# Two-layer conditioned transformer backbone with feed-forward blocks and three sequence mixers

A Trainium2 kernel in Tile, and a series of changes to it. Each change is traced through the code, then its result is given.

The kernel keeps the activations `x` in SBUF as 8 chunks of 128 features by 512 tokens and runs two layers of `ffn`, `mixers`, `ffn`, then a final norm. Each dense product splits both operands into a rounded high part and a remainder and accumulates three matmuls per chunk in PSUM tiles of tag `p`, which has eight slots of one bank each. `norm_mod` is a generator that writes the normalised pair `h` for one token class in stages, so that its steps sit between matmuls of the other class. `Beside` holds further generators, such as `ada`, `rope` and the attention heads, and `tick()` advances them by a fraction of a step per group of matmuls. TensorE runs in the order in which the code issues it, while the framework derives the semaphores and gives out the slots from the recorded reads and writes.

## The inputs

The reference program's inputs, by name, type and shape:

~~~text
x: float32 [1, 256, 1024]
c: float32 [1, 1024]
ctx: float32 [1, 256, 1024]
c_ctx: float32 [1024]
w_ada: float32 [2, 1024, 9216]
b_ada: float32 [2, 9216]
norm_g: float32 [2, 3, 1024]
ffn_w1: float32 [2, 2, 1024, 5632]
ffn_w2: float32 [2, 2, 2816, 1024]
w_in: float32 [2, 1024, 8208]
ml_conv_w: float32 [2, 3, 1024]
ml_conv_b: float32 [2, 1024]
ml_gate_b: float32 [2, 16]
ml_norm_g: float32 [2, 512]
df_lambda: float32 [2, 4, 64]
df_norm_g: float32 [2, 512]
na_rel_bias: float32 [2, 8, 15, 31]
w_branch: float32 [2, 3, 512, 1024]
w_out: float32 [2, 1024, 1024]
final_g: float32 [1024]
~~~

## The kernel

This version passes the check below.

~~~python
import math
from contextlib import ExitStack
import numpy as np
import concourse.bass as bass
import concourse.tile as tile
from concourse import mybir
from concourse._compat import with_exitstack
F32 = mybir.dt.float32
F32R = mybir.dt.float32r
AF = mybir.ActivationFunctionType
ALU = mybir.AluOpType
AX = mybir.AxisListType
P = 128
D = 1024
KC = D // P
L = 2
FF = 2816
NF = FF // P
NCTX = 256
NLAT = 256
T = NCTX + NLAT
NT = T // P
EPS = 1e-6
HML = 4
HDF = 4
HNA = 8
SLICES = (slice(0, NCTX), slice(NCTX, T))
W2CUT = (0, 8, 15, 22)
TILE_G = 52
MASKED = -1.0e30
class Beside:
    def __init__(self):
        self.now = []
    def add(self, gen, steps, ticks):
        self.now.append([gen, steps / max(ticks, 1), 0.0])
    def tick(self):
        for e in list(self.now):
            e[2] += e[1]
            while e[2] >= 1.0:
                e[2] -= 1.0
                if next(e[0], "end") == "end":
                    self.now.remove(e)
                    break
    def drain(self, gen=None):
        for e in list(self.now):
            if gen is None or e[0] is gen:
                for _ in e[0]:
                    pass
                self.now.remove(e)
@with_exitstack
def tile_backbone(ctx: ExitStack, tc: tile.TileContext, I, out: bass.AP):
    nc = tc.nc
    mm = nc.tensor.matmul
    ctx.enter_context(tc.manual_schedule(engines={mybir.EngineType.PE}))
    cp = ctx.enter_context(tc.tile_pool(name="cp", bufs=1))
    wp = ctx.enter_context(tc.tile_pool(name="wp", bufs=3))
    hp = ctx.enter_context(tc.tile_pool(name="hp", bufs=1))
    np_ = ctx.enter_context(tc.tile_pool(name="np", bufs=2))
    ps = ctx.enter_context(tc.tile_pool(name="ps", bufs=8, space=bass.MemoryType.PSUM))
    beside = Beside()
    tick = beside.tick
    def psum():
        return ps.tile([P, 512], F32, tag="p", name="p")
    def const(name, shape, eng=None):
        t = cp.tile(shape, F32, name="c_" + name)
        (eng or nc.scalar).dma_start(out=t, in_=I[name])
        return t
    cT = const("cT", [P, KC, 2])
    b_ada = const("b_ada", [P, L, 9, KC])
    norm_g = const("norm_g", [P, L, 3, KC])
    ident = const("ident", [P, P])
    x = cp.tile([P, KC, T], F32, name="x")
    for dt in range(KC):
        nc.scalar.dma_start(out=x[:, dt, :], in_=I["xT"][:, dt, :])
    final_g = const("final_g", [P, KC])
    ones = cp.tile([P, P], F32, name="ones")
    nc.gpsimd.memset(ones, 1.0)
    half = cp.tile([P, 8], F32, name="half")
    nc.gpsimd.memset(half, -0.5)
    modT = [cp.tile([P, 9, 2, KC], F32, name=f"modT{l}") for l in range(L)]
    amod = [cp.tile([P, 3, 2, KC], F32, name=f"amod{l}") for l in range(L)]
    gmod = [cp.tile([P, 3, 2, KC], F32, name=f"gmod{l}") for l in range(L)]
    sc = cp.tile([P, KC, 32], F32, name="sc")
    nc.gpsimd.memset(sc, 0.0)
    th = cp.tile([P, KC, 2], F32, name="cth")
    nc.scalar.activation(th, cT, AF.Tanh, scale=0.5)
    nc.vector.scalar_tensor_tensor(th, th, 1.0, cT, ALU.add, ALU.mult)
    nc.vector.tensor_scalar_mul(sc[:, :, 0:2], th, 0.5)
    def ada(l, mods):
        for mod in mods:
            pa = psum()
            for kc in range(KC):
                raw = wp.tile([P, 1024], F32, tag="raw", name="raw", bufs=4)
                nc.sync.dma_start(out=raw, in_=I["w_ada"][l, kc * P:(kc + 1) * P, mod * D:(mod + 1) * D])
                for j in range(4):
                    mm(pa[32 * j:32 * j + 32, 0:256], sc[:, kc, :], raw[:, j * 256:(j + 1) * 256],
                       start=kc == 0, stop=kc == KC - 1)
                yield
            rows = np_.tile([P, 256], F32, tag="rows", name="rows", bufs=1)
            nc.scalar.copy(rows, pa[:, 0:256])
            yield
            pt = psum()
            for q in range(2):
                nc.tensor.transpose(pt[:, q * P:(q + 1) * P], rows[:, q * P:(q + 1) * P], ident)
            v = pt[:, 0:256].rearrange("p (q j c) -> p j q c", q=2, j=4)
            for cls in range(2):
                nc.vector.tensor_tensor(
                    modT[l][:, mod, cls, :].rearrange("p (j q) -> p j q", j=4), v[:, :, :, cls],
                    b_ada[:, l, mod, :].rearrange("p (j q) -> p j q", j=4), ALU.add)
            which, what = divmod(mod, 3)
            if what == 1:
                for cls in range(2):
                    nc.vector.scalar_tensor_tensor(amod[l][:, which, cls, :], modT[l][:, mod, cls, :], 1.0,
                                                   norm_g[:, l, which, :], ALU.add, ALU.mult)
            elif what == 2:
                nc.vector.tensor_scalar_mul(gmod[l][:, which], modT[l][:, mod], 0.5 if which == 1 else 0.25)
    def split(hi, lo, src):
        nc.scalar.copy(hi, src)
        nc.vector.tensor_sub(lo, src, hi.bitcast(F32))
    def weights(src, n=1024, extra=None):
        raw = wp.tile([P, 1024], F32, tag="raw", name="raw", bufs=4)
        nc.sync.dma_start(out=raw[:, :n], in_=src)
        hi = (extra or wp).tile([P, 1024], F32R, tag="whi", name="whi")
        lo = (extra or wp).tile([P, 1024], F32R, tag="wlo", name="wlo")
        split(hi[:, :n], lo[:, :n], raw[:, :n])
        return hi, lo
    def three(dst, w, wat, a, aat, start, stop):
        mm(dst, w[0][:, wat], a[1][:, aat[0], aat[1]], start=start, stop=False)
        mm(dst, w[0][:, wat], a[0][:, aat[0], aat[1]], start=False, stop=False)
        mm(dst, w[1][:, wat], a[0][:, aat[0], aat[1]], start=False, stop=stop)
    def dense(pt, w, k0, a, at, first, last, n=KC):
        for k in range(n):
            three(pt[:, at], w, slice(k * P, (k + 1) * P), a, (k0 + k, at), first and k == 0, last and k == n - 1)
            tick()
    def split_pair(name):
        return (hp.tile([P, KC, T], F32R, tag="hhi", name="hhi"),
                hp.tile([P, KC, T], F32R, tag="hlo", name="hlo"))
    ssq = cp.tile([P, T], F32, name="ssq")
    def square_sum(dt, cs):
        if dt == 0:
            nc.scalar.activation(ssq[:, cs], x[:, dt, cs], AF.Square)
            return
        sq = np_.tile([P, 256], F32, tag="sq", name="sq", bufs=2)
        nc.scalar.activation(sq, x[:, dt, cs], AF.Square)
        nc.vector.tensor_tensor(ssq[:, cs], ssq[:, cs], sq, ALU.add)
    def rstd_rows(cs):
        n = (cs.stop - cs.start) // P
        p1 = psum()
        for t in range(n):
            mm(p1[:, t:t + 1], ssq[:, cs.start + t * P:cs.start + (t + 1) * P], ones[:, 0:1], start=True, stop=True)
        r = np_.tile([P, 4], F32, tag="r", name="r")
        nc.vector.tensor_scalar(r[:, :n], p1[:, :n], 1.0 / D, EPS, ALU.mult, ALU.add)
        nc.gpsimd.tensor_tensor(r[:, :n], r[:, :n], half[:, :n], ALU.pow)
        dg = np_.tile([P, 2, P], F32, tag="dg", name="dg", bufs=1)
        yield
        p2 = psum()
        for t in range(n):
            nc.vector.tensor_scalar_mul(dg[:, t, :], ident, r[:, t:t + 1])
            mm(p2[:, t * P:(t + 1) * P], ones, dg[:, t, :], start=True, stop=True)
        yield p2
    def norm_mod(l, which, h, cls):
        cs = SLICES[cls]
        rows = rstd_rows(cs)
        yield next(rows)
        rb = next(rows)
        yield
        for kc in range(KC):
            u = np_.tile([P, 256], F32, tag="u", name="u")
            shift = modT[l][:, 3 * which, cls, kc:kc + 1]
            nc.vector.scalar_tensor_tensor(u, x[:, kc, cs], amod[l][:, which, cls, kc:kc + 1], rb[:, 0:256],
                                           ALU.mult, ALU.mult)
            nc.scalar.activation(h[0][:, kc, cs], u, AF.Identity, bias=shift)
            nc.vector.scalar_tensor_tensor(h[1][:, kc, cs], u, shift, h[0][:, kc, cs].bitcast(F32),
                                           ALU.add, ALU.subtract)
        yield
    def residual(l, which, dt, pt, cls, nxt):
        cs = SLICES[cls]
        nc.vector.scalar_tensor_tensor(x[:, dt, cs], pt[:, cs], gmod[l][:, which, cls, dt:dt + 1],
                                       x[:, dt, cs], ALU.mult, ALU.add)
        if nxt:
            square_sum(dt, cs)
    def norm_begin(l, which, h, before):
        g, g1 = norm_mod(l, which, h, 0), norm_mod(l, which, h, 1)
        if before is None:
            vec = ada(l, (3 * which,))
            for f in (g, g1, vec, vec, vec, vec, g, g1):
                next(f)
            for _ in vec:
                pass
            next(g)
            next(g1)
            return g1
        before(0)
        next(g)
        before(1)
        next(g)
        next(g)
        before(2)
        return g1
    stack = {}
    def open_pool(name):
        e = stack["pool"] = ExitStack()
        return e.enter_context(tc.tile_pool(name=name, bufs=1, reuse_waits="tile"))
    def close_pool():
        stack.pop("pool").close()
    def ffn(l, i, classes, out_classes_next, before=None):
        which = 2 * i
        cs = slice(SLICES[classes[0]].start, SLICES[classes[-1]].stop)
        both = len(classes) == 2
        h = split_pair("h")
        w1 = I["w1"][l, i]
        w2 = I["w2"][l, i]
        gen = None
        if both:
            gen = norm_begin(l, which, h, before)
        else:
            for _ in norm_mod(l, which, h, classes[0]):
                pass
        pool = open_pool(f"ff{l}{i}")
        ghi = pool.tile([P, NF, T], F32R, name="ghi")
        glo = pool.tile([P, NF, T], F32R, name="glo")
        def act(j, pa, pb):
            g = pool.tile([P, T], F32, tag="g", name="g", bufs=1)[:, cs]
            nc.scalar.activation(g, pa[:, cs], AF.Tanh, scale=0.5)
            nc.vector.scalar_tensor_tensor(g, g, 1.0, pa[:, cs], ALU.add, ALU.mult)
            nc.vector.tensor_tensor(g, g, pb[:, cs], ALU.mult)
            split(ghi[:, j, cs], glo[:, j, cs], g)
        def w1_unit(k, extra=None):
            return weights(w1[k], extra=extra)
        if both:
            ws = [w1_unit(k, pool if k == 3 else None) for k in range(4)]
            pts = [psum() for _ in range(4)]
            for cls in (0, 1):
                at = SLICES[cls]
                for k in (0, 2):
                    for kc in range(KC):
                        for n in (k, k + 1):
                            three(pts[n][:, at], ws[n], slice(kc * P, (kc + 1) * P), h, (kc, at), kc == 0, kc == KC - 1)
                            tick()
                        if cls == 0 and k == 0 and kc in (3, KC - 1):
                            next(gen, None)
                    if cls == 0 and k == 0:
                        next(gen, None)
                    if cls == 1:
                        act(k // 2, pts[k], pts[k + 1])
        for j in range(2 if both else 0, NF):
            pts = []
            for k in (2 * j, 2 * j + 1):
                w = w1_unit(k)
                pts.append(psum())
                dense(pts[-1], w, 0, h, cs, True, True)
            act(j, *pts)
        g = (ghi, glo)
        cuts = list(zip(W2CUT, W2CUT[1:]))
        def unit(dt, u, extra=None):
            a, b = cuts[u]
            return weights(w2[dt][:, a * P:b * P], (b - a) * P, extra)
        def run(pt, w, u, at):
            a, b = cuts[u]
            dense(pt, w, a, g, at, a == 0, b == NF, b - a)
        def whole(dt):
            pt = psum()
            for u in range(len(cuts)):
                run(pt, unit(dt, u), u, cs)
            for cls in classes:
                residual(l, which, dt, pt, cls, cls in out_classes_next)
        if not both:
            for dt in range(KC):
                whole(dt)
            close_pool()
            return None
        for dt in range(KC - 2):
            whole(dt)
        p6, p6t, p7 = psum(), psum(), psum()
        for u in range(2):
            w = unit(6, u)
            run(p6, w, u, SLICES[0])
            run(p6t, w, u, SLICES[1])
        w6 = unit(6, 2, pool)
        c, t = SLICES
        run(p6, w6, 2, c)
        residual(l, which, 6, p6, 0, 0 in out_classes_next)
        w7 = [unit(7, u) for u in range(3)]
        for u in range(3):
            run(p7, w7[u], u, c)
        residual(l, which, 7, p7, 0, 0 in out_classes_next)
        def end(k):
            if k == 0:
                run(p6t, w6, 2, t)
                residual(l, which, 6, p6t, 1, 1 in out_classes_next)
            elif k == 1:
                run(p7, w7[0], 0, t)
                run(p7, w7[1], 1, t)
            else:
                run(p7, w7[2], 2, t)
                residual(l, which, 7, p7, 1, 1 in out_classes_next)
                close_pool()
        return end
    def mixers(l, before):
        full = l < L - 1
        c0 = 0 if full else NCTX
        qc = slice(c0, T)
        nq = T - c0
        qts = range(c0 // P, NT)
        lam_init = 0.8 - 0.6 * math.exp(-0.3 * l)
        allc = slice(0, T)
        wf = I["wf"][l]
        wv = I["wv"][l]
        h = split_pair("h")
        gen = norm_begin(l, 1, h, before)
        mp = open_pool(f"mx{l}")
        def small(shape, tag, bufs=2):
            return mp.tile(shape, F32, tag=tag, name=tag, bufs=bufs)
        def t2k(name):
            return mp.tile([P, T], F32, tag="t2k", name=name, bufs=17)
        def loaded(name, shape, src):
            t = mp.tile(shape, F32, name=name)
            nc.scalar.dma_start(out=t, in_=src)
            return t
        gb = loaded("gb", [P, 1], I["gate_b"][:, l:l + 1])
        cw = loaded("cw", [P, 2 * HML, 3], I["conv_w"][l])
        cb = loaded("cb", [P, 2 * HML], I["conv_b"][l])
        mg = loaded("mg", [P, 4], I["ml_g"][l])
        dfg = loaded("dfg", [P, 4], I["df_g"][l])
        def proj(tile_i, cs):
            w = weights(wf[tile_i])
            pt = psum()
            dense(pt, w, 0, h, cs, True, True)
            return pt
        def v_part(pts, w, u, ts):
            for k2 in range(2):
                kc = 2 * u + k2
                wat = slice(k2 * 512, (k2 + 1) * 512)
                for t in ts:
                    at = slice(t * P, (t + 1) * P)
                    mm(pts[t], h[0][:, kc, at], w[1][:, wat], start=kc == 0, stop=False)
                    mm(pts[t], h[0][:, kc, at], w[0][:, wat], start=False, stop=False)
                    mm(pts[t], h[1][:, kc, at], w[0][:, wat], start=False, stop=kc == KC - 1)
                    tick()
        def proj_v(vi):
            pts = [psum() for _ in range(NT)]
            for u in range(4):
                v_part(pts, weights(wv[vi, u]), u, range(NT))
            return pts
        def v_tile(name, ones_too=False):
            v = mp.tile([P, NT, HML, 132], F32, tag="v", name=name, bufs=2)
            if ones_too:
                nc.gpsimd.memset(v[:, :, :, 128:132], 1.0)
            return v
        def pow_rstd(ss, n):
            nc.vector.tensor_scalar(ss, ss, 1.0 / n, EPS, ALU.mult, ALU.add)
            nc.gpsimd.tensor_tensor(ss, ss, half[:, 0:4], ALU.pow)
        def transposed(tiles):
            pt = psum()
            for k, a in enumerate(tiles):
                nc.tensor.transpose(pt[:, k * P:(k + 1) * P], a, ident)
            return pt
        def spread(products, aux=None, steps=1, ticks=1):
            if aux:
                beside.add(aux, steps, ticks)
            for f in products:
                f()
            if aux:
                beside.drain(aux)
        ysum = mp.tile([P, KC, T], F32, name="ysum")
        def gate(i, dt, tag="tg"):
            pg = proj(28 + i * KC + dt, qc)
            t = t2k("tg2") if tag == "t2k" else mp.tile([P, T], F32, tag="tg", name="tg", bufs=2)
            nc.scalar.activation(t[:, qc], pg[:, qc], AF.Tanh, scale=0.5)
            return t
        def branch(i, d2, oT, tgs, y=None):
            w = weights(I["wb"][l, i, d2])
            for k2 in range(2):
                dt = 2 * d2 + k2
                tg = tgs[k2]
                pt = psum()
                for k in range(4):
                    three(pt[:, qc], w, slice((4 * k2 + k) * P, (4 * k2 + k + 1) * P), oT, (k, qc), k == 0, k == 3)
                    tick()
                if i == 0:
                    nc.vector.scalar_tensor_tensor(ysum[:, dt, qc], tg[:, qc], 1.0, pt[:, qc], ALU.add, ALU.mult)
                else:
                    nc.vector.scalar_tensor_tensor(tg[:, qc], tg[:, qc], 1.0, pt[:, qc], ALU.add, ALU.mult)
                    nc.vector.tensor_tensor(ysum[:, dt, qc], ysum[:, dt, qc], tg[:, qc], ALU.add)
                if y:
                    split(y[0][:, dt, qc], y[1][:, dt, qc], ysum[:, dt, qc])
        def merge(i, d2, oT):
            branch(i, d2, oT[0], [gate(i, 2 * d2 + k2) for k2 in range(2)])
        def out_pair():
            return (mp.tile([P, 4, T], F32R, tag="ohi", name="ohi", bufs=1),
                    mp.tile([P, 4, T], F32R, tag="olo", name="olo", bufs=1))
        v1 = v_tile("v1", True)
        pv1 = [psum() for _ in range(NT)]
        pg = psum()
        wv0, wv1 = weights(wv[0, 0]), weights(wv[0, 1])
        wg = weights(wf[TILE_G])
        v_part(pv1, wv0, 0, (0, 1))
        next(gen)
        v_part(pv1, wv1, 1, (0, 1))
        next(gen)
        next(gen)
        dense(pg, wg, 0, h, SLICES[0], True, True)
        v_part(pv1, wv0, 0, (2, 3))
        v_part(pv1, wv1, 1, (2, 3))
        dense(pg, wg, 0, h, SLICES[1], True, True)
        z = t2k("z")
        nc.vector.tensor_scalar_add(z, pg, gb)
        for u in (2, 3):
            v_part(pv1, weights(wv[0, u]), u, range(NT))
        for t, pt in enumerate(pv1):
            nc.scalar.copy(v1[:, t, :, 0:128], pt.rearrange("p (h e) -> p h e", h=HML))
        e = t2k("e")
        nc.scalar.activation(e[0:64], z[0:64], AF.Abs)
        nc.scalar.activation(e[0:64], e[0:64], AF.Exp, scale=-1.0)
        nc.scalar.activation(e[0:64], e[0:64], AF.Ln, bias=1.0)
        lf = t2k("lf")
        nc.vector.scalar_tensor_tensor(lf[0:64], z[0:64], 0.0, e[0:64], ALU.min, ALU.subtract)
        def rev(a):
            return a.rearrange("p (s t) -> p s t", s=2)[:, :, ::-1]
        def fwd(a):
            return a.rearrange("p (s t) -> p s t", s=2)
        s0, si = t2k("s0"), t2k("si")
        nc.vector.tensor_copy(s0[0:32], lf[0:32])
        nc.vector.tensor_copy(fwd(s0[32:64]), rev(lf[32:64]))
        nc.vector.tensor_copy(si[0:32], z[64:96])
        nc.vector.tensor_copy(fwd(si[32:64]), rev(z[96:128]))
        def scan(a, op):
            b = t2k("scan")
            d = 1
            while d < T:
                nc.vector.tensor_copy(b[0:64, 0:d], a[0:64, 0:d])
                nc.vector.tensor_tensor(b[0:64, d:T], a[0:64, d:T], a[0:64, 0:T - d], op)
                a, b = b, (a if d > 1 else t2k("scan2"))
                d *= 2
            return a
        bc = scan(s0, ALU.add)
        gs = t2k("gs")
        nc.vector.tensor_sub(gs[0:64], si[0:64], bc[0:64])
        cm = scan(gs, ALU.max)
        ms = t2k("ms")
        nc.vector.tensor_scalar_max(ms[0:64], cm[0:64], 0.0)
        zt = t2k("zt")
        mt = mp.tile([64, T], F32, name="mt")
        nc.vector.tensor_copy(zt[0:32], gs[0:32])
        nc.vector.tensor_copy(fwd(zt[32:64]), rev(gs[32:64]))
        nc.vector.tensor_copy(mt[0:32], ms[0:32])
        nc.vector.tensor_copy(fwd(mt[32:64]), rev(ms[32:64]))
        nc.vector.tensor_tensor(zt[64:96], bc[0:32], ms[0:32], ALU.add)
        nc.vector.tensor_tensor(fwd(zt[96:128]), rev(bc[32:64]), rev(ms[32:64]), ALU.add)
        ztT = mp.tile([P, NT, 4, HML], F32, name="ztT")
        em = mp.tile([P, NT, 2, HML], F32, name="em")
        def gates_done():
            pz = transposed([zt[:, t * P:(t + 1) * P] for t in range(NT)])
            nc.vector.tensor_copy(ztT, pz.rearrange("p (t g c) -> p t g c", t=NT, g=4)[:, :, :, 0:HML])
            nc.scalar.activation(em, ztT[:, :, 2:4, :], AF.Exp, scale=-1.0)
        nc.vector.tensor_scalar_mul(mg, mg, 0.5)
        nc.vector.tensor_scalar_mul(dfg, dfg, 1.0 - lam_init)
        def conv_silu(pt, ti, cs):
            nseg = (cs.stop - cs.start) // 256
            src = pt[:, cs].rearrange("p (s t) -> p s t", s=nseg)
            y = t2k("y")
            yv = y[:, cs].rearrange("p (s t) -> p s t", s=nseg)
            nc.vector.tensor_scalar(yv, src, cw[:, ti, 1:2], cb[:, ti:ti + 1], ALU.mult, ALU.add)
            nc.vector.scalar_tensor_tensor(yv[:, :, 1:256], src[:, :, 0:255], cw[:, ti, 0:1], yv[:, :, 1:256],
                                           ALU.mult, ALU.add)
            nc.vector.scalar_tensor_tensor(yv[:, :, 0:255], src[:, :, 1:256], cw[:, ti, 2:3], yv[:, :, 0:255],
                                           ALU.mult, ALU.add)
            t = t2k("yt")
            nc.scalar.activation(t[:, cs], y[:, cs], AF.Tanh, scale=0.5)
            nc.vector.scalar_tensor_tensor(y[:, cs], t[:, cs], 1.0, y[:, cs], ALU.add, ALU.mult)
            return y
        qk = {}
        def ml_qk(hd):
            qk[hd] = (conv_silu(proj(hd, qc), hd, qc), conv_silu(proj(4 + hd, allc), 4 + hd, allc))
        reach = {}
        for a in range(NT):
            reach[0, a] = [b for b in range(NT) if b >= a and b in qts]
            reach[1, a] = [b for b in range(NT) if b in qts and
                           ((a < 2 and (b >= 2 or b <= a)) or (a >= 2 and 2 <= b <= a))]
        hs = {b: mp.tile([P, HML, P], F32, tag="hs", name="hs", bufs=4) for b in qts}
        hss = {b: mp.tile([P, 4], F32, tag="hss", name="hss", bufs=4) for b in qts}
        qscale = 0.25 * 128 ** -0.5
        def in_runs(bs):
            runs = []
            for b in bs:
                if runs and runs[-1][1] == b:
                    runs[-1][1] = b + 1
                else:
                    runs.append([b, b + 1])
            return [slice(b0 * P, b1 * P) for b0, b1 in runs]
        def ml_head(hd):
            q, k = qk.pop(hd)
            pm = []
            for dr in range(2):
                pn = psum()
                r = 32 * dr + hd
                mm(pn[:, qc], nident[0:64, r:r + 1].to_broadcast([64, P]), mt[:, qc], start=True, stop=True)
                nm = t2k("nm")
                nc.scalar.copy(nm[:, qc], pn[:, qc])
                pm.append(nm)
                yield
            yield
            yield
            pw = {}
            for a in range(NT):
                at = slice(a * P, (a + 1) * P)
                rs = slice(c0, T) if a < 2 else slice(NCTX, T)
                pS = psum()
                mm(pS[:, rs], k[:, at], q[:, rs], start=True, stop=True)
                for dr in range(2):
                    bs = reach[dr, a]
                    if not bs:
                        continue
                    w = t2k("w")
                    gcol = ztT[:, a, dr, hd:hd + 1]
                    if a in bs:
                        nc.vector.scalar_tensor_tensor(w[:, at], pm[dr][:, at], gcol, tri[:, dr, :], ALU.add, ALU.add)
                        nc.scalar.activation(w[:, at], w[:, at], AF.Exp)
                    for bb in in_runs([b for b in bs if b != a]):
                        nc.scalar.activation(w[:, bb], pm[dr][:, bb], AF.Exp, bias=gcol)
                    for bb in in_runs(bs):
                        nc.vector.scalar_tensor_tensor(w[:, bb], pS[:, bb], qscale, w[:, bb], ALU.mult, ALU.mult)
                    pw[dr, a] = w
                yield
            yield
            for b in qts:
                bb = slice(b * P, (b + 1) * P)
                pv = psum()
                for dr in range(2):
                    ks = [a for a in range(NT) if b in reach[dr, a]]
                    for a in ks:
                        mm(pv[:, 256 * dr:256 * dr + 130], pw[dr, a][:, bb], v1[:, a, hd, 0:130],
                           start=a == ks[0], stop=a == ks[-1])
                den = small([P, 2], "den", 4)
                nc.vector.tensor_copy(den, pv.rearrange("p (d c) -> p d c", d=2)[:, :, 128])
                nc.vector.scalar_tensor_tensor(den, den, -1.0, den, ALU.mult, ALU.max)
                nc.vector.tensor_tensor(den, den, em[:, b, :, hd], ALU.max)
                nc.vector.reciprocal(den, den)
                nc.vector.tensor_scalar_mul(hs[b][:, hd, :], pv[:, 0:128], den[:, 0:1])
                nc.vector.scalar_tensor_tensor(hs[b][:, hd, :], pv[:, 256:384], den[:, 1:2], hs[b][:, hd, :],
                                               ALU.mult, ALU.add)
                junk = small([P, P], "junk", 1)
                nc.scalar.activation(junk, hs[b][:, hd, :], AF.Square, accum_out=hss[b][:, hd:hd + 1])
                yield
        def normed(hs, hss):
            for b in qts:
                pow_rstd(hss[b], P)
                nc.vector.tensor_tensor(hs[b], hs[b], hss[b].unsqueeze(2).to_broadcast([P, HML, P]), ALU.mult)
        def ml_out(hd, oT):
            po = proj(8 + hd, qc)
            to = t2k("to")
            nc.scalar.activation(to[:, qc], po[:, qc], AF.Tanh, scale=0.5)
            pt = transposed([hs[b][:, hd, :] for b in qts])
            v = t2k("ov")[:, qc]
            nc.vector.tensor_scalar_mul(v, pt[:, 0:nq], mg[:, hd:hd + 1])
            nc.vector.scalar_tensor_tensor(v, to[:, qc], 1.0, v, ALU.add, ALU.mult)
            split(oT[0][:, hd, qc], oT[1][:, hd, qc], v)
        def rope(y, pt, cs):
            nc.scalar.copy(y[:, cs], pt[:, cs])
            yield
            yield
            lat = SLICES[1]
            pr = psum()
            mm(pr[:, 0:256], perm, y[:, lat], start=True, stop=True)
            t = mp.tile([P, 256], F32, tag="rt", name="rt", bufs=1)
            nc.vector.tensor_tensor(t, pr[:, 0:256], sinT, ALU.mult)
            nc.vector.tensor_tensor(y[:, lat], y[:, lat], cosT, ALU.mult)
            nc.vector.tensor_tensor(y[:, lat], y[:, lat], t, ALU.add)
        def df_qk(hd):
            qk[hd] = []
            for ti, cs, name in ((12 + hd, qc, "dq"), (16 + hd, allc, "dk")):
                pt = proj(ti, cs)
                y = t2k(name)
                qk[hd].append(y)
                g = rope(y, pt, cs)
                next(g)
                beside.add(g, 2, 6)
                turning.append(g)
        turning = []
        ds, dss = {}, {}
        def piped(stages, items):
            state = {}
            for step in range(len(items) + len(stages) - 1):
                for s, f in enumerate(stages):
                    n = step - s
                    if 0 <= n < len(items):
                        state[n] = f(items[n], state.get(n))
                        yield
        def df_head(hd):
            q, k = qk.pop(hd)
            def scores(b, _):
                bb = slice(b * P, (b + 1) * P)
                nk = T if b >= 2 else NCTX
                es = []
                mx = small([P, 2], "dmx", 4)
                sm = small([P, 2], "dsm", 4)
                pSs = [psum(), psum()]
                for j in range(2):
                    jj = slice(64 * j, 64 * j + 64)
                    mm(pSs[j][:, 0:nk], q[jj, bb], k[jj, 0:nk], start=True, stop=True)
                for j, pS in enumerate(pSs):
                    nc.vector.reduce_max(out=mx[:, j:j + 1], in_=pS[:, 0:nk], axis=AX.X)
                    nc.vector.tensor_scalar_mul(mx[:, j:j + 1], mx[:, j:j + 1], -0.125)
                    e = t2k("de")
                    nc.scalar.activation(e[:, 0:nk], pS[:, 0:nk], AF.Exp, bias=mx[:, j:j + 1], scale=0.125,
                                         accum_out=sm[:, j:j + 1])
                    es.append(e)
                nc.vector.reciprocal(sm, sm)
                nc.vector.tensor_tensor(sm[:, 1:2], sm[:, 1:2], nlam[:, l:l + 1], ALU.mult)
                nc.vector.tensor_scalar_mul(es[0][:, 0:nk], es[0][:, 0:nk], sm[:, 0:1])
                nc.vector.scalar_tensor_tensor(es[0][:, 0:nk], es[1][:, 0:nk], sm[:, 1:2], es[0][:, 0:nk],
                                               ALU.mult, ALU.add)
                return es[0]
            def turned(b, p):
                nk = T if b >= 2 else NCTX
                pt = transposed([p[:, a * P:(a + 1) * P] for a in range(nk // P)])
                pT = t2k("pT")
                nc.scalar.copy(pT[:, 0:nk], pt[:, 0:nk])
                return pT
            def read(b, pT):
                nk = T if b >= 2 else NCTX
                po = psum()
                for a in range(nk // P):
                    mm(po[:, 0:P], pT[:, a * P:(a + 1) * P], vdv[:, a, hd * P:(hd + 1) * P],
                       start=a == 0, stop=a == nk // P - 1)
                junk = small([P, P], "junk", 1)
                nc.scalar.activation(junk, po[:, 0:P], AF.Square, accum_out=dss[b][:, hd:hd + 1])
                nc.vector.tensor_copy(ds[b][:, hd, :], po[:, 0:P])
            return piped((scores, turned, read), list(qts))
        def df_out(oT):
            for hd in range(HDF):
                pt = transposed([ds[b][:, hd, :] for b in qts])
                nc.scalar.mul(oT[0][:, hd, qc], pt[:, 0:nq], dfg[:, hd:hd + 1])
                nc.vector.scalar_tensor_tensor(oT[1][:, hd, qc], pt[:, 0:nq], dfg[:, hd:hd + 1],
                                               oT[0][:, hd, qc].bitcast(F32), ALU.mult, ALU.subtract)
        relb = I["relb"]
        def na_bias(b, hp2):
            raw = t2k("braw").rearrange("p (r c) -> p r c", c=64)
            for r2 in range(2):
                r = 2 * (b - 2) + r2
                for j in range(2):
                    src = bass.AP(relb.tensor, relb.offset + ((l * HNA + 2 * hp2 + j) * 15 + 7 - r) * 127,
                                  [[1, 64], [127, 4], [1, 64]])
                    nc.gpsimd.dma_start(out=raw[64 * r2:64 * r2 + 64, 4 * j:4 * j + 4, :], in_=src)
            bt = t2k("bias")
            nc.vector.scalar_tensor_tensor(bt.rearrange("p (r c) -> p r c", c=64),
                                           raw[:, :, ::-1], 8.0,
                                           nmask.unsqueeze(1).to_broadcast([P, 8, 64]), ALU.mult, ALU.add)
            return bt
        def na_qk(hp2):
            got = []
            for ti, cs, name in ((20 + hp2, qc, "nq"), (24 + hp2, allc, "nk")):
                pt = proj(ti, cs)
                t = t2k(name)
                nc.scalar.copy(t[:, cs], pt[:, cs])
                got.append(t)
            qk[hp2] = got
        ns, nsum = {}, {}
        def na_pair(hp2):
            q, k = qk.pop(hp2)
            bias = {b: na_bias(b, hp2) for b in (2, 3)}
            def scores(b, _):
                bb = slice(b * P, (b + 1) * P)
                nk = T if b >= 2 else NCTX
                pSs = [psum(), psum()]
                for j in range(2):
                    jj = slice(64 * j, 64 * j + 64)
                    mm(pSs[j][:, 0:nk], q[jj, bb], k[jj, 0:nk], start=True, stop=True)
                es = []
                for j, pS in enumerate(pSs):
                    hd = 2 * hp2 + j
                    if b >= 2:
                        nc.vector.tensor_tensor(pS[:, NCTX:T], pS[:, NCTX:T], bias[b][:, 256 * j:256 * (j + 1)], ALU.add)
                    mx = small([P, 1], "nmx", 4)
                    nc.vector.reduce_max(out=mx, in_=pS[:, 0:nk], axis=AX.X)
                    nc.vector.tensor_scalar_mul(mx, mx, -0.125)
                    e = t2k("ne")
                    nc.scalar.activation(e[:, 0:nk], pS[:, 0:nk], AF.Exp, bias=mx, scale=0.125,
                                         accum_out=nsum[b][:, hd:hd + 1])
                    es.append(e)
                nc.vector.reciprocal(nsum[b][:, 2 * hp2:2 * hp2 + 2], nsum[b][:, 2 * hp2:2 * hp2 + 2])
                return es
            def turned(b, es):
                nk = T if b >= 2 else NCTX
                got = []
                for e in es:
                    pt = transposed([e[:, a * P:(a + 1) * P] for a in range(nk // P)])
                    pT = t2k("nT")
                    nc.scalar.copy(pT[:, 0:nk], pt[:, 0:nk])
                    got.append(pT)
                return got
            def read(b, pTs):
                nk = T if b >= 2 else NCTX
                po = psum()
                for j, pT in enumerate(pTs):
                    hd = 2 * hp2 + j
                    for a in range(nk // P):
                        mm(po[:, 64 * j:64 * j + 64], pT[:, a * P:(a + 1) * P], vnv[:, a, hd * 64:(hd + 1) * 64],
                           start=a == 0, stop=a == nk // P - 1)
                two = slice(2 * hp2, 2 * hp2 + 2)
                nc.vector.tensor_tensor(ns[b][:, two, :], po[:, 0:128].rearrange("p (h d) -> p h d", h=2),
                                        nsum[b][:, two].unsqueeze(2).to_broadcast([P, 2, 64]), ALU.mult)
            return piped((scores, turned, read), list(qts))
        def na_out(oT):
            for k in range(4):
                pt = transposed([ns[b][:, 2 * k:2 * k + 2, :].rearrange("p h d -> p (h d)") for b in qts])
                nc.scalar.copy(oT[0][:, k, qc], pt[:, 0:nq])
                nc.vector.tensor_sub(oT[1][:, k, qc], pt[:, 0:nq], oT[0][:, k, qc].bitcast(F32))
        def do(f, *a):
            return lambda: f(*a)
        nb = len(qts)
        ml_qk(0)
        vd = v_tile("vd")
        vdv = vd.rearrange("p t h c -> p t (h c)")
        for t, pt in enumerate(proj_v(1)):
            nc.scalar.copy(vdv[:, t, 0:512], pt)
        gates_done()
        for hd in range(4):
            spread([do(ml_qk, hd + 1) if hd < 3 else do(df_qk, 0)], ml_head(hd), 9 + nb, 16)
        normed(hs, hss)
        oT = [out_pair()]
        for hd in range(HML):
            ml_out(hd, oT[0])
        for b in qts:
            ds[b] = mp.tile([P, HML, P], F32, tag="hs", name="ds", bufs=4)
            dss[b] = mp.tile([P, 4], F32, tag="hss", name="dss", bufs=4)
        for hd in range(3):
            while turning:
                beside.drain(turning.pop())
            spread([do(df_qk, hd + 1), do(merge, 0, hd, oT)], df_head(hd), 3 * nb, 38)
        vn = v_tile("vn")
        vnv = vn.rearrange("p t h c -> p t (h c)")
        def na_v():
            for t, pt in enumerate(proj_v(2)):
                nc.scalar.copy(vnv[:, t, 0:512], pt)
        while turning:
            beside.drain(turning.pop())
        spread([do(merge, 0, 3, oT), na_v], df_head(3), 3 * nb, 50)
        normed(ds, dss)
        na_qk(0)
        oT = [out_pair()]
        df_out(oT[0])
        for b in qts:
            ns[b] = mp.tile([P, HNA, 64], F32, tag="hs", name="ns", bufs=4)
            nsum[b] = small([P, HNA], "nsum", 4)
        for hp2 in range(3):
            spread([do(na_qk, hp2 + 1), do(merge, 1, hp2, oT)], na_pair(hp2), 3 * nb, 38)
        tgs = []
        spread([do(merge, 1, 3, oT)] + [lambda dt=dt: tgs.append(gate(2, dt, "t2k")) for dt in range(6)],
               na_pair(3), 3 * nb, 60)
        tgs.append(gate(2, 6, "t2k"))
        oT = [out_pair()]
        na_out(oT[0])
        tgs.append(gate(2, 7, "t2k"))
        y = split_pair("y")
        for d2 in range(4):
            branch(2, d2, oT[0], tgs[2 * d2:2 * d2 + 2], y)
        beside.drain()
        def out_tile(dt, pt, w, at):
            dense(pt, w, 0, y, at, True, True)
        for dt in range(KC - 3 if full else KC):
            pt = psum()
            out_tile(dt, pt, weights(I["wo"][l, dt]), qc)
            for cls in (0, 1) if full else (1,):
                residual(l, 1, dt, pt, cls, True)
        if not full:
            close_pool()
            return None
        rest = []
        for dt in range(KC - 3, KC):
            rest.append((dt, psum(), weights(I["wo"][l, dt])))
            out_tile(*rest[-1], SLICES[0])
            residual(l, 1, dt, rest[-1][1], 0, True)
        def end(k):
            dt, pt, w = rest[k]
            out_tile(dt, pt, w, SLICES[1])
            residual(l, 1, dt, pt, 1, True)
            if k == 2:
                close_pool()
        return end
    for _ in ada(0, (1,)):
        pass
    for dt in range(KC):
        for cls in (0, 1):
            square_sum(dt, SLICES[cls])
    nident = const("nident", [P, P])
    tri = const("tri", [P, 2, P])
    perm = const("perm", [P, P])
    cosT = const("cosT", [P, 256])
    sinT = const("sinT", [P, 256])
    nmask = const("nmask", [P, 64])
    nlam = cp.tile([P, L], F32, name="nlam")
    with tc.tile_pool(name="lamp", bufs=1) as lp:
        lv = lp.tile([P, L, 4, 64], F32, name="lv")
        nc.scalar.dma_start(out=lv, in_=I["df_lam"].unsqueeze(0).to_broadcast([P, L, 4, 64]))
        pr = lp.tile([P, L, 2, 64], F32, name="pr")
        nc.vector.tensor_tensor(pr, lv[:, :, 0::2, :], lv[:, :, 1::2, :], ALU.mult)
        ls = lp.tile([P, L, 2], F32, name="ls")
        nc.vector.tensor_reduce(out=ls, in_=pr, axis=AX.X, op=ALU.add)
        nc.scalar.activation(ls, ls, AF.Exp)
        for l in range(L):
            li = 0.8 - 0.6 * math.exp(-0.3 * l)
            nc.vector.tensor_sub(nlam[:, l:l + 1], ls[:, l, 1:2], ls[:, l, 0:1])
            nc.vector.tensor_scalar_add(nlam[:, l:l + 1], nlam[:, l:l + 1], -li)
    def vectors(*of):
        for l, mods in of:
            yield from ada(l, mods)
    end = None
    for l in range(L):
        last = l == L - 1
        beside.add(ada(l, (2, 3, 4)), 30, 480)
        end = ffn(l, 0, (0, 1), (0, 1), end)
        beside.drain()
        beside.add(ada(l, (5, 6, 7)), 30, 600)
        end = mixers(l, end)
        beside.add(vectors((l, (8,))) if last else vectors((l, (8,)), (l + 1, (0, 1))), 10 if last else 30, 300 if last else 480)
        end = ffn(l, 1, (1,) if last else (0, 1), (0, 1), end)
        beside.drain()
    rows = rstd_rows(SLICES[1])
    next(rows)
    rb = next(rows)
    for kc in range(KC):
        o = np_.tile([P, 256], F32, tag="u", name="o")
        nc.vector.scalar_tensor_tensor(o, x[:, kc, SLICES[1]], final_g[:, kc:kc + 1], rb[:, 0:256], ALU.mult, ALU.mult)
        nc.sync.dma_start(out=out[kc * P:(kc + 1) * P, :], in_=o)
def _rope():
    t = np.arange(NLAT)
    row = (t // 64).astype(np.float32)
    col = (t % 64).astype(np.float32)
    fr = (np.float32(10000.0) ** (-np.arange(0, 32, 2, dtype=np.float32) / np.float32(32))).astype(np.float32)
    ang = np.concatenate([row[:, None] * fr, col[:, None] * fr], axis=-1).astype(np.float32)
    return np.cos(ang).T.astype(np.float32), np.sin(ang).T.astype(np.float32)
def _constants():
    eye = np.eye(P, dtype=np.float32)
    s = np.arange(P)
    tri = np.zeros((P, 2, P), np.float32)
    tri[:, 0, :] = np.where(s[:, None] <= s[None, :], 0.0, MASKED)
    tri[:, 1, :] = np.where(s[:, None] >= s[None, :], 0.0, MASKED)
    cos, sin = _rope()
    cosT = np.tile(cos, (4, 1))
    sinT = np.concatenate([-sin, sin, -sin, sin], axis=0)
    perm = np.zeros((P, P), np.float32)
    for m in range(P):
        perm[m + 32 if (m // 32) % 2 == 0 else m - 32, m] = 1.0
    c = np.arange(64)
    lo = np.clip(c - 8, 0, 48)
    ok = (c[None, :] >= lo[:, None]) & (c[None, :] < lo[:, None] + 16)
    nmask = np.tile(np.where(ok, 0.0, MASKED).astype(np.float32), (2, 1))
    return dict(ident=eye, nident=-eye, tri=tri, perm=perm, cosT=cosT, sinT=np.ascontiguousarray(sinT), nmask=nmask)
def _layout(i):
    a = {k: np.asarray(v) for k, v in i.items()}
    o = {}
    def cols(v, *lead):
        return np.ascontiguousarray(np.moveaxis(v.reshape(*v.shape[:-1], -1, P), -1, 0))
    o["xT"] = np.ascontiguousarray(
        np.concatenate([a["ctx"][0], a["x"][0]], 0).T.reshape(KC, P, T).transpose(1, 0, 2))
    o["cT"] = np.ascontiguousarray(np.stack([a["c_ctx"], a["c"][0]], -1).reshape(KC, P, 2).transpose(1, 0, 2))
    o["w_ada"] = np.ascontiguousarray(a["w_ada"])
    o["b_ada"] = cols(a["b_ada"]).reshape(P, L, 9, KC)
    o["norm_g"] = cols(a["norm_g"])
    o["final_g"] = cols(a["final_g"])
    def blocks(w, n):
        lead = w.shape[:-2]
        k = w.shape[-2] // P
        w = w.reshape(*lead, k, P, n, P)
        m = len(lead)
        return np.ascontiguousarray(np.moveaxis(w, (m + 2, m + 1, m, m + 3), (m, m + 1, m + 2, m + 3))).reshape(
            *lead, n, P, k * P)
    w1 = a["ffn_w1"].reshape(L, 2, D, 2, NF, P).transpose(0, 1, 2, 4, 3, 5).reshape(L, 2, D, 2 * FF)
    o["w1"] = blocks(w1, 2 * NF)
    o["w2"] = blocks(a["ffn_w2"], KC)
    w_in = a["w_in"]
    gate = w_in[:, :, 2048:2064].reshape(L, D, 2, 2, HML)
    gpad = np.zeros((L, D, 4, 32), w_in.dtype)
    gpad[:, :, 0, :HML] = gate[:, :, 0, 1]
    gpad[:, :, 1, :HML] = gate[:, :, 1, 1]
    gpad[:, :, 2, :HML] = gate[:, :, 0, 0]
    gpad[:, :, 3, :HML] = gate[:, :, 1, 0]
    gpad = gpad.reshape(L, D, P)
    at = 2064
    mq, mk, mv, mo = (w_in[:, :, 512 * j:512 * (j + 1)] for j in range(4))
    dq, dk, dv, nq, nk, nv = (w_in[:, :, at + 512 * j:at + 512 * (j + 1)] for j in range(6))
    gates = w_in[:, :, at + 3072:]
    o["wf"] = blocks(np.concatenate([mq, mk, mo, dq, dk, nq, nk, gates, gpad], -1), TILE_G + 1)
    wv = np.stack([mv, dv, nv], 1)
    o["wv"] = np.ascontiguousarray(wv.reshape(L, 3, 4, 2, P, 512).transpose(0, 1, 2, 4, 3, 5)).reshape(L, 3, 4, P, 1024)
    wb = blocks(a["w_branch"], KC)
    o["wb"] = np.ascontiguousarray(wb.reshape(L, 3, 4, 2, P, 512).transpose(0, 1, 2, 4, 3, 5)).reshape(L, 3, 4, P, 1024)
    o["wo"] = blocks(a["w_out"], KC)
    o["conv_w"] = np.ascontiguousarray(a["ml_conv_w"].reshape(L, 3, 8, P).transpose(0, 3, 2, 1))
    o["conv_b"] = np.ascontiguousarray(a["ml_conv_b"].reshape(L, 8, P).transpose(0, 2, 1))
    gb = a["ml_gate_b"].reshape(L, 2, 2, HML)
    gbp = np.zeros((L, 4, 32), gb.dtype)
    gbp[:, 0, :HML] = gb[:, 0, 1]
    gbp[:, 1, :HML] = gb[:, 1, 1]
    gbp[:, 2, :HML] = gb[:, 0, 0]
    gbp[:, 3, :HML] = gb[:, 1, 0]
    o["gate_b"] = np.ascontiguousarray(gbp.reshape(L, P).T)
    o["ml_g"] = np.ascontiguousarray(a["ml_norm_g"].reshape(L, 4, P).transpose(0, 2, 1))
    o["df_g"] = np.ascontiguousarray(a["df_norm_g"].reshape(L, 4, P).transpose(0, 2, 1))
    o["df_lam"] = np.ascontiguousarray(a["df_lambda"])
    rel = np.zeros((L, HNA, 15, 127), a["na_rel_bias"].dtype)
    rel[:, :, :, 48:79] = a["na_rel_bias"][:, :, :, ::-1]
    o["relb"] = rel
    o.update(_constants())
    return o
def kernel(**inputs):
    import concourse.bacc as _bacc
    from concourse.bass_utils import run_bass_kernel_spmd as _run
    nc = _bacc.Bacc("TRN2", target_bir_lowering=False, num_devices=1)
    arrays, aps = {}, {}
    for name, a in _layout(inputs).items():
        arrays[f"in_{name}"] = a
        aps[name] = nc.dram_tensor(f"in_{name}", a.shape, mybir.dt.from_np(a.dtype), kind="ExternalInput").ap()
    out = nc.dram_tensor("out_0", (D, NLAT), F32, kind="ExternalOutput").ap()
    with tile.TileContext(nc) as tc:
        tile_backbone(tc, aps, out)
    r = _run(nc, [arrays], core_ids=[0])
    return np.ascontiguousarray(r.results[0]["out_0"].T).reshape(1, NLAT, D)
~~~

## The check

Each version is built for the chip and then run in the instruction-level simulator with its race detector on. The run must end, and the outputs must be finite and agree with the reference within bounds. A version can fail by a data race (a PSUM bank conflict among them), a semaphore race, a deadlock, NaN or inf, wrong values, a read of memory that it has not written, or a refusal by the build. The simulator fills memory that was never written with NaN and refuses most reads of bytes that still belong to an earlier tile. Tile gives a tile its slot at its first write; tiles of one tag take their slots in the order in which the code first writes them, while other ready work may be reordered; a deadlock over slots is found when the kernel is built.

## Change 1, to the kernel above

~~~diff
--- before.py
+++ after.py
@@ -163,7 +163,6 @@
         rows = rstd_rows(cs)
         yield next(rows)
         rb = next(rows)
-        yield
         for kc in range(KC):
             u = np_.tile([P, 256], F32, tag="u", name="u")
             shift = modT[l][:, 3 * which, cls, kc:kc + 1]
@@ -180,23 +179,18 @@
         if nxt:
             square_sum(dt, cs)
     def norm_begin(l, which, h, before):
-        g, g1 = norm_mod(l, which, h, 0), norm_mod(l, which, h, 1)
-        if before is None:
-            vec = ada(l, (3 * which,))
-            for f in (g, g1, vec, vec, vec, vec, g, g1):
-                next(f)
-            for _ in vec:
-                pass
-            next(g)
-            next(g1)
-            return g1
-        before(0)
+        g = norm_mod(l, which, h, 0)
+        if before:
+            before(0)
         next(g)
-        before(1)
+        if before:
+            before(1)
         next(g)
-        next(g)
-        before(2)
-        return g1
+        if before:
+            before(2)
+        for _ in g:
+            pass
+        return norm_mod(l, which, h, 1)
     stack = {}
     def open_pool(name):
         e = stack["pool"] = ExitStack()
@@ -238,9 +232,7 @@
                             three(pts[n][:, at], ws[n], slice(kc * P, (kc + 1) * P), h, (kc, at), kc == 0, kc == KC - 1)
                             tick()
                         if cls == 0 and k == 0 and kc in (3, KC - 1):
-                            next(gen, None)
-                    if cls == 0 and k == 0:
-                        next(gen, None)
+                            next(gen)
                     if cls == 1:
                         act(k // 2, pts[k], pts[k + 1])
         for j in range(2 if both else 0, NF):
@@ -397,7 +389,6 @@
         v_part(pv1, wv0, 0, (0, 1))
         next(gen)
         v_part(pv1, wv1, 1, (0, 1))
-        next(gen)
         next(gen)
         dense(pg, wg, 0, h, SLICES[0], True, True)
         v_part(pv1, wv0, 0, (2, 3))
~~~

The change removes one `yield` from `norm_mod`, rewrites `norm_begin` to finish the first class and return a fresh generator for the second, and adjusts the `next(gen)` calls. Two things are to be checked: whether the `next(gen)` calls in `ffn` and `mixers` write all of `h` for `SLICES[1]` before its matmuls, and whether every `modT` entry that `norm_mod` reads has been written by `ada`.

Without the bare `yield`, `norm_mod` stops twice: after the first stage of `rstd_rows`, and after the `kc` loop that writes `h`. `ffn` calls `next(gen)` at `kc` 3 and 7 of the `cls == 0`, `k == 0` pass, and `mixers` calls it once after each of its first two `v_part` lines. Two calls meet two stops, and the matmuls on `SLICES[1]` come later in the code, so the first place holds.

For layer 0 the calls of `ada` now cover mod 1 in the opening loop, then mods 2 to 4, 5 to 7 and 8 through `beside`; the further `(l + 1, (0, 1))` belongs to layer 1. Mod 0 of layer 0 came from `vec = ada(l, (3 * which,))`, which the diff deletes.

In the first `ffn`, `which` is 0 and `before` is `None`. The second `next(g)` enters the loop with `shift = modT[l][:, 3 * which, cls, kc:kc + 1]`, row 0 of `modT[0]`. `nc.scalar.activation(..., bias=shift)` reads that column while only row 1 has been written, so it reads memory never written.

Verdict: it reads memory that it has not written, or goes out of bounds.

Result: the version read memory that it had not written, or went out of bounds.

~~~text
RuntimeError: Attempt to read data for sbuf tensor modT0_95 (id: 14) accessed memory that's uninitialized
~~~

## Change 2, to the kernel above

~~~diff
--- before.py
+++ after.py
@@ -163,7 +163,6 @@
         rows = rstd_rows(cs)
         yield next(rows)
         rb = next(rows)
-        yield
         for kc in range(KC):
             u = np_.tile([P, 256], F32, tag="u", name="u")
             shift = modT[l][:, 3 * which, cls, kc:kc + 1]
@@ -180,23 +179,18 @@
         if nxt:
             square_sum(dt, cs)
     def norm_begin(l, which, h, before):
-        g, g1 = norm_mod(l, which, h, 0), norm_mod(l, which, h, 1)
-        if before is None:
-            vec = ada(l, (3 * which,))
-            for f in (g, g1, vec, vec, vec, vec, g, g1):
-                next(f)
-            for _ in vec:
-                pass
-            next(g)
-            next(g1)
-            return g1
-        before(0)
+        g = norm_mod(l, which, h, 0)
+        if before:
+            before(0)
         next(g)
-        before(1)
+        if before:
+            before(1)
         next(g)
-        next(g)
-        before(2)
-        return g1
+        if before:
+            before(2)
+        for _ in g:
+            pass
+        return norm_mod(l, which, h, 1)
     stack = {}
     def open_pool(name):
         e = stack["pool"] = ExitStack()
@@ -237,10 +231,10 @@
                         for n in (k, k + 1):
                             three(pts[n][:, at], ws[n], slice(kc * P, (kc + 1) * P), h, (kc, at), kc == 0, kc == KC - 1)
                             tick()
-                        if cls == 0 and k == 0 and kc in (3, KC - 1):
-                            next(gen, None)
+                        if cls == 0 and k == 2 and kc == 3:
+                            next(gen)
                     if cls == 0 and k == 0:
-                        next(gen, None)
+                        next(gen)
                     if cls == 1:
                         act(k // 2, pts[k], pts[k + 1])
         for j in range(2 if both else 0, NF):
@@ -395,16 +389,15 @@
         wv0, wv1 = weights(wv[0, 0]), weights(wv[0, 1])
         wg = weights(wf[TILE_G])
         v_part(pv1, wv0, 0, (0, 1))
-        next(gen)
         v_part(pv1, wv1, 1, (0, 1))
         next(gen)
+        dense(pg, wg, 0, h, SLICES[0], True, True)
         next(gen)
-        dense(pg, wg, 0, h, SLICES[0], True, True)
-        v_part(pv1, wv0, 0, (2, 3))
-        v_part(pv1, wv1, 1, (2, 3))
         dense(pg, wg, 0, h, SLICES[1], True, True)
         z = t2k("z")
         nc.vector.tensor_scalar_add(z, pg, gb)
+        v_part(pv1, wv0, 0, (2, 3))
+        v_part(pv1, wv1, 1, (2, 3))
         for u in (2, 3):
             v_part(pv1, weights(wv[0, u]), u, range(NT))
         for t, pt in enumerate(pv1):
@@ -499,8 +492,6 @@
                 nc.scalar.copy(nm[:, qc], pn[:, qc])
                 pm.append(nm)
                 yield
-            yield
-            yield
             pw = {}
             for a in range(NT):
                 at = slice(a * P, (a + 1) * P)
@@ -555,10 +546,9 @@
             nc.vector.tensor_scalar_mul(v, pt[:, 0:nq], mg[:, hd:hd + 1])
             nc.vector.scalar_tensor_tensor(v, to[:, qc], 1.0, v, ALU.add, ALU.mult)
             split(oT[0][:, hd, qc], oT[1][:, hd, qc], v)
-        def rope(y, pt, cs):
+        def rope(pt, cs, tag):
+            y = t2k(tag)
             nc.scalar.copy(y[:, cs], pt[:, cs])
-            yield
-            yield
             lat = SLICES[1]
             pr = psum()
             mm(pr[:, 0:256], perm, y[:, lat], start=True, stop=True)
@@ -566,17 +556,11 @@
             nc.vector.tensor_tensor(t, pr[:, 0:256], sinT, ALU.mult)
             nc.vector.tensor_tensor(y[:, lat], y[:, lat], cosT, ALU.mult)
             nc.vector.tensor_tensor(y[:, lat], y[:, lat], t, ALU.add)
+            return y
         def df_qk(hd):
-            qk[hd] = []
-            for ti, cs, name in ((12 + hd, qc, "dq"), (16 + hd, allc, "dk")):
-                pt = proj(ti, cs)
-                y = t2k(name)
-                qk[hd].append(y)
-                g = rope(y, pt, cs)
-                next(g)
-                beside.add(g, 2, 6)
-                turning.append(g)
-        turning = []
+            pq = proj(12 + hd, qc)
+            pk = proj(16 + hd, allc)
+            qk[hd] = (rope(pq, qc, "dq"), rope(pk, allc, "dk"))
         ds, dss = {}, {}
         def piped(stages, items):
             state = {}
@@ -710,14 +694,17 @@
             return lambda: f(*a)
         nb = len(qts)
         ml_qk(0)
+        gates_done()
+        for hd in range(3):
+            spread([do(ml_qk, hd + 1)], ml_head(hd), 7 + nb, 16)
         vd = v_tile("vd")
         vdv = vd.rearrange("p t h c -> p t (h c)")
-        for t, pt in enumerate(proj_v(1)):
-            nc.scalar.copy(vdv[:, t, 0:512], pt)
-        gates_done()
-        for hd in range(4):
-            spread([do(ml_qk, hd + 1) if hd < 3 else do(df_qk, 0)], ml_head(hd), 9 + nb, 16)
+        def df_v():
+            for t, pt in enumerate(proj_v(1)):
+                nc.scalar.copy(vdv[:, t, 0:512], pt)
+        spread([df_v], ml_head(3), 7 + nb, 32)
         normed(hs, hss)
+        df_qk(0)
         oT = [out_pair()]
         for hd in range(HML):
             ml_out(hd, oT[0])
@@ -725,16 +712,12 @@
             ds[b] = mp.tile([P, HML, P], F32, tag="hs", name="ds", bufs=4)
             dss[b] = mp.tile([P, 4], F32, tag="hss", name="dss", bufs=4)
         for hd in range(3):
-            while turning:
-                beside.drain(turning.pop())
             spread([do(df_qk, hd + 1), do(merge, 0, hd, oT)], df_head(hd), 3 * nb, 38)
         vn = v_tile("vn")
         vnv = vn.rearrange("p t h c -> p t (h c)")
         def na_v():
             for t, pt in enumerate(proj_v(2)):
                 nc.scalar.copy(vnv[:, t, 0:512], pt)
-        while turning:
-            beside.drain(turning.pop())
         spread([do(merge, 0, 3, oT), na_v], df_head(3), 3 * nb, 50)
         normed(ds, dss)
         na_qk(0)
@@ -748,10 +731,10 @@
         tgs = []
         spread([do(merge, 1, 3, oT)] + [lambda dt=dt: tgs.append(gate(2, dt, "t2k")) for dt in range(6)],
                na_pair(3), 3 * nb, 60)
-        tgs.append(gate(2, 6, "t2k"))
+        for dt in (6, 7):
+            tgs.append(gate(2, dt, "t2k"))
         oT = [out_pair()]
         na_out(oT[0])
-        tgs.append(gate(2, 7, "t2k"))
         y = split_pair("y")
         for d2 in range(4):
             branch(2, d2, oT[0], tgs[2 * d2:2 * d2 + 2], y)
@@ -778,7 +761,7 @@
             if k == 2:
                 close_pool()
         return end
-    for _ in ada(0, (1,)):
+    for _ in ada(0, (1, 0)):
         pass
     for dt in range(KC):
         for cls in (0, 1):
~~~

The change simplifies `norm_begin`, `norm_mod` and `rope`, moves mod 0 into the opening `ada` call, and runs the `vd` projection beside `ml_head(3)`. Two things are to be checked: whether the two `next(gen)` calls in `ffn` and in `mixers` write `h` for `SLICES[1]` before it is read, and whether the eight `p` slots suffice while `df_v` holds four beside `ml_head(3)`.

`norm_mod` now stops twice: after the first stage of `rstd_rows`, and after the `kc` loop. In `ffn` the first `next(gen)` follows the `cls == 0`, `k == 0` pass and the second comes at `k == 2`, `kc == 3`; the `cls == 1` matmuls start after that. In `mixers` one call precedes `dense(pg, wg, 0, h, SLICES[0], True, True)` and one follows it, and `dense` on `SLICES[1]` and the `v_part` calls on `(2, 3)` stand below both. So `h` is complete for each reader, and in layer 0 its `shift` for mod 0 comes from `ada(0, (1, 0))`.

`proj_v(1)` keeps four `p` tiles open from `u` = 0 until the copies into `vdv`. Each step of `ml_head(3)` makes at most one tile, `pn`, `pS` or `pv`, and issues its last reader before it yields. The `ada` generator in `beside` can keep `pa` open across its steps, and it issues the copy that ends `pa` before it makes `pt`. `tick` runs one step at a time, so the count is at most 4 + 1 + 1 = 6 of eight slots, and no first write waits for a tile that a later matmul must finish.

Verdict: it passes the check.

Result: the version passed the check.

## Change 3, on top of change 2

~~~diff
--- before.py
+++ after.py
@@ -163,6 +163,7 @@
         rows = rstd_rows(cs)
         yield next(rows)
         rb = next(rows)
+        yield
         for kc in range(KC):
             u = np_.tile([P, 256], F32, tag="u", name="u")
             shift = modT[l][:, 3 * which, cls, kc:kc + 1]
~~~

The change adds a bare `yield` to `norm_mod` between `rb = next(rows)` and the loop over `kc`. Two things are to be checked: whether `norm_begin` still runs the first class's generator through that loop, and whether the `next(gen)` calls in `ffn` and `mixers` carry the second class's generator through it before `h` at `SLICES[1]` is read.

`norm_begin` advances the first class's generator with two calls of `next(g)` and then runs `for _ in g: pass`. With the added `yield` the generator stops after the first stage of `rstd_rows`, after `rb = next(rows)`, and after the `kc` loop. The two calls reach the second stop, and the `for` loop carries the generator through the writes and to its end. `h` for `SLICES[0]` is complete.

The returned generator is fresh and needs three calls to pass the `kc` loop. `ffn` makes two: after the `cls == 0`, `k == 0` pass, and at `k == 2`, `kc == 3`. The second call ends at the new `yield`, with `rb` formed and no column of `h` written for `SLICES[1]`.

In the first `ffn` the pass `cls` = 1 then starts at `kc` = 0. The first matmul of `three` takes `a[1][:, aat[0], aat[1]]`, which is the `hlo` tile at columns 256 to 511. That is the first `hlo` tile of the run, so those bytes have never been written. `mixers` is short by one call as well, but it comes after this `ffn`.

Verdict: it reads memory that it has not written, or goes out of bounds.

Result: the version read memory that it had not written, or went out of bounds.

~~~text
RuntimeError: Attempt to read data for sbuf tensor hlo_295 (id: 66) accessed memory that's uninitialized
~~~

## Change 4, on top of change 2

~~~diff
--- before.py
+++ after.py
@@ -231,10 +231,8 @@
                         for n in (k, k + 1):
                             three(pts[n][:, at], ws[n], slice(kc * P, (kc + 1) * P), h, (kc, at), kc == 0, kc == KC - 1)
                             tick()
-                        if cls == 0 and k == 2 and kc == 3:
+                        if cls == 0 and k == 0 and kc in (3, KC - 1):
                             next(gen)
-                    if cls == 0 and k == 0:
-                        next(gen)
                     if cls == 1:
                         act(k // 2, pts[k], pts[k + 1])
         for j in range(2 if both else 0, NF):
~~~

The change moves the two `next(gen)` calls in `ffn` to `kc` 3 and `KC - 1` of the first class's `k == 0` pass. Two things are to be checked: whether these two calls run `norm_mod` far enough to write `h` for `SLICES[1]` before the second class's matmuls, and whether the `p` slots suffice for `pts` and the tiles of `rstd_rows` at the new points.

In the version it starts from, `norm_mod` stops after the first stage of `rstd_rows` and again after the `kc` loop. `norm_begin` returns a fresh generator for the second class. The new condition `cls == 0 and k == 0 and kc in (3, KC - 1)` is true at `kc` 3 and 7, two calls. The first forms `r` from `p1`; the second forms `p2` and writes all eight chunks of both parts of `h` at `SLICES[1]`. The remaining `cls == 0` pass, `k == 2`, reads only columns 0 to 255, and `cls == 1` follows it, so every read of columns 256 to 511 comes after its write.

A tile takes its slot at its first write. At `kc` 3 only `pts[0]` and `pts[1]` have been written; `pts[2]` and `pts[3]` wait for `k == 2`. The last reader of `p1` is issued before the generator yields, and that of `p2` before the loop ends. Beside them `ada` keeps one `pa` open at a time. At the two calls this makes 2 + 1 + 1 = 4 tiles, and in the `k == 2` pass 4 + 1 = 5, of eight slots.

Verdict: it passes the check.

Result: the version passed the check.

## Change 5, on top of change 2

~~~diff
--- before.py
+++ after.py
@@ -392,12 +392,11 @@
         v_part(pv1, wv1, 1, (0, 1))
         next(gen)
         dense(pg, wg, 0, h, SLICES[0], True, True)
-        next(gen)
+        v_part(pv1, wv0, 0, (2, 3))
+        v_part(pv1, wv1, 1, (2, 3))
         dense(pg, wg, 0, h, SLICES[1], True, True)
         z = t2k("z")
         nc.vector.tensor_scalar_add(z, pg, gb)
-        v_part(pv1, wv0, 0, (2, 3))
-        v_part(pv1, wv1, 1, (2, 3))
         for u in (2, 3):
             v_part(pv1, weights(wv[0, u]), u, range(NT))
         for t, pt in enumerate(pv1):
~~~

The change removes the second `next(gen)` in `mixers` and moves the `v_part` calls for tiles 2 and 3 ahead of the `SLICES[1]` `dense` into `pg`. Two things are to be checked: whether `wv0`, `wv1` and `wg` all keep their weight slots until their last reads, and whether `h` for `SLICES[1]` is written before those `v_part` and `dense` calls read it.

`wv0`, `wv1` and `wg` come from three `weights` calls and fill the three slots of `whi` and of `wlo`. The moved `v_part` lines and the second `dense` read them, and the next `weights` call is the one in `for u in (2, 3)`, below all of these. The first place holds.

In the version it starts from, `norm_mod` stops twice, after the first stage of `rstd_rows` and after the `kc` loop, and `norm_begin` hands back a generator that has not been started. The one remaining `next(gen)` in `mixers` therefore ends at the first stop, with `r` formed and nothing stored in `h` at `SLICES[1]`.

`v_part(pv1, wv0, 0, (2, 3))` is the first reader of those columns. Its first matmul takes `h[0][:, kc, at]` with `kc` = 0 and `at` = 256 to 383, the `hhi` tile. Pool `hp` has `bufs=1`, so this tile shares its one slot with the `hhi` of the preceding `ffn`. The first class's writes claimed the slot but covered only columns 0 to 255; the bytes read still belong to the `ffn` tile and hold its activations.

Verdict: it reads memory that it has not written, or goes out of bounds.

Result: the version read memory that it had not written, or went out of bounds.

~~~text
RuntimeError: Attempt to read data for sbuf tensor hhi_2930 (id: 354) accessed memory that's potentially conflicting with
  - hhi_294 (line 136, id: 65)
~~~

## Change 6, to the kernel above

~~~diff
--- before.py
+++ after.py
@@ -733,8 +733,6 @@
         def na_v():
             for t, pt in enumerate(proj_v(2)):
                 nc.scalar.copy(vnv[:, t, 0:512], pt)
-        while turning:
-            beside.drain(turning.pop())
         spread([do(merge, 0, 3, oT), na_v], df_head(3), 3 * nb, 50)
         normed(ds, dss)
         na_qk(0)
@@ -748,10 +746,10 @@
         tgs = []
         spread([do(merge, 1, 3, oT)] + [lambda dt=dt: tgs.append(gate(2, dt, "t2k")) for dt in range(6)],
                na_pair(3), 3 * nb, 60)
-        tgs.append(gate(2, 6, "t2k"))
+        for dt in (6, 7):
+            tgs.append(gate(2, dt, "t2k"))
         oT = [out_pair()]
         na_out(oT[0])
-        tgs.append(gate(2, 7, "t2k"))
         y = split_pair("y")
         for d2 in range(4):
             branch(2, d2, oT[0], tgs[2 * d2:2 * d2 + 2], y)
@@ -778,7 +776,7 @@
             if k == 2:
                 close_pool()
         return end
-    for _ in ada(0, (1,)):
+    for _ in ada(0, (1, 0)):
         pass
     for dt in range(KC):
         for cls in (0, 1):
~~~

The change drops the `turning` drain before the last `df_head`, issues `gate` 7 before `na_out`, and adds mod 0 to the opening `ada` call. Two things are to be checked: whether both `rope` generators of `df_qk(3)` finish through `tick` before `df_head(3)` reads their tiles, and whether `modT[0]` for mod 0 is right when `norm_begin` also runs `ada` for it.

`df_qk(3)` runs in the `spread` of `hd` = 2. It calls `next(g)` once, to the first `yield` of `rope`, and then `beside.add(g, 2, 6)`, a rate of 1/3 step per tick. Two more steps remain, and the second runs the rotation and returns "end", so six ticks finish a generator. After the `dq` generator is added, `proj(16 + hd, allc)` gives eight ticks. After the `dk` generator, `merge(0, 2, oT)` gives eight in each of two gates and eight in `branch`. Both rotations are issued before the next `spread` makes `df_head(3)`, whose score matmuls read the tiles.

`ada(0, (1, 0))` writes `modT[0]` row 0 from `sc`, `w_ada` and `b_ada`. In `norm_begin` the `before is None` branch runs `ada(l, (3 * which,))`, again mod 0, from the same inputs, so the second write stores the same values. `for _ in vec: pass` completes it before the third `next(g)` and `next(g1)` enter the loops that read `shift`. The moved `gate` 7 takes one more `t2k` slot, eight of 17 for `tgs`, and still reads `h` before `branch` first writes `y` in the same slots.

Verdict: it passes the check.

Result: the version passed the check.

## Change 7, to the kernel above

~~~diff
--- before.py
+++ after.py
@@ -733,8 +733,6 @@
         def na_v():
             for t, pt in enumerate(proj_v(2)):
                 nc.scalar.copy(vnv[:, t, 0:512], pt)
-        while turning:
-            beside.drain(turning.pop())
         spread([do(merge, 0, 3, oT), na_v], df_head(3), 3 * nb, 50)
         normed(ds, dss)
         na_qk(0)
~~~

The change removes the loop that drains the `turning` generators before the `spread` that runs `df_head(3)`. Two things are to be checked: whether both `rope` generators started by `df_qk(3)` reach their end through `tick` before `df_head(3)` reads `q` and `k`, and whether the entries left in `turning` and `beside.now` have no effect on later work.

`rope` has two yields, and `df_qk` reaches the first with its own `next(g)`. `beside.add(g, 2, 6)` then sets 2/6 of a step per tick, so the third tick reaches the second `yield` and the sixth runs the `perm` matmul and the three vector lines and returns "end". For `df_qk(3)` the `dq` generator gets eight ticks from the `dense` inside `proj(16 + hd, allc)`. The `dk` generator gets 24 from `merge(0, 2, oT)`: eight in each `gate` and eight in `branch`. Both have issued their last write to the `dq` and `dk` tiles before that `spread` returns, and `df_head(3)` pops `qk` and issues its first score matmul in the next one.

On "end", `tick` executes `self.now.remove(e)`, so `beside.now` holds neither entry. The removed loop would have called `drain` with generators that match no entry there. `turning` keeps two finished generators to the end of this `mixers` call. The loop over `hd` in `range(3)`, which pops from it, is already past, and `turning = []` makes a new list in the next layer's call.

Verdict: it passes the check.

Result: the version passed the check.
